# A change to a kernel

A Trainium2 kernel in raw Bass. Each change is traced through the code before it is run; then its result is given, and at the end why.

## The inputs

From the reference program:

~~~python
D_MODEL = 2048
BATCH = 1
SEQ = 256
DEPTH = 1
DEC_BATCH = 8
DEC_SEQ = 4
PAST_LEN = 2048
PAGE_SIZE = 128
GDN_HEADS = 8
GDN_DK = 128
GDN_DV = 128
GDN_CONV = 4
MLSTM_HEADS = 8
MLSTM_DK = 128
MLSTM_DV = 128
D_FF = 5632
FFN_CONV = 3
CHUNK = 64
EPS = 1e-6
GDN_QK = GDN_HEADS * GDN_DK
GDN_V = GDN_HEADS * GDN_DV
GDN_QKV = 2 * GDN_QK + GDN_V
ML_QK = MLSTM_HEADS * MLSTM_DK
ML_V = MLSTM_HEADS * MLSTM_DV
ML_QKV = 2 * ML_QK + ML_V
IN_SIZES = (GDN_QKV, GDN_V, GDN_HEADS, GDN_HEADS, ML_QKV, MLSTM_HEADS, MLSTM_HEADS, ML_V, D_MODEL, D_MODEL)
IN_COLS = sum(IN_SIZES)
kernel_name = 'hybrid_gdn_mlstm_convffn_step'
~~~

The reference program's inputs, by name, type and shape:

~~~text
x_prompt: float32 [1, 256, 2048]
x_sample: float32 [8, 4, 2048]
state_gdn_conv: float32 [1, 8, 3, 3072]
state_gdn_S: float32 [1, 8, 8, 128, 128]
state_ml_C: float32 [1, 8, 8, 128, 128]
state_ml_n: float32 [1, 8, 8, 128]
state_ml_m: float32 [1, 8, 8]
state_ffn_conv: float32 [1, 8, 2, 11264]
norm_mix_w: float32 [1, 2048]
w_in: float32 [1, 2048, 12320]
gdn_conv_w: float32 [1, 4, 3072]
gdn_A_log: float32 [1, 8]
gdn_dt_bias: float32 [1, 8]
gdn_norm_w: float32 [1, 128]
w_branch_a: float32 [1, 1024, 2048]
ml_b_i: float32 [1, 8]
ml_b_f: float32 [1, 8]
w_branch_b: float32 [1, 1024, 2048]
w_out: float32 [1, 2048, 2048]
norm_ffn_w: float32 [1, 2048]
w_up: float32 [1, 2048, 11264]
ffn_conv_w: float32 [1, 3, 11264]
w_down: float32 [1, 5632, 2048]
norm_final_w: float32 [2048]
~~~

## The kernel

This version passes the check below. Parts that the changes do not touch are left out, as marked.

~~~python
import itertools
import concourse.bass as bass
from concourse import mybir
from concourse.alu_op_type import AluOpType as ALU
from contextlib import ExitStack
P = 128
F32 = mybir.dt.float32
F32R = mybir.dt.float32r
ACT = mybir.ActivationFunctionType
EPS = 1e-6
NEG = -1e30
SIG_MIN = -40.0
# ... lines 13 to 21 left out
class Steps:
    def __init__(self, sem, names):
        self.sem, self.names, self.at = sem, names.split(), 0
        assert len(set(self.names)) == len(self.names)
    def done(self, name):
        assert self.names[self.at % len(self.names)] == name, (name, self.names[self.at % len(self.names)])
        self.at += 1
        return self.sem, 1
    def after(self, name, r=0):
        return self.sem, r * len(self.names) + self.names.index(name) + 1
    def before(self, r):
        return self.sem, r * len(self.names)
# ... lines 34 to 43 left out
def build(nc, a, o):
    D = a["w_in"].shape[1]
    KT = D // P
    TP = a["x_prompt"].shape[1]
    NB, L = a["x_sample"].shape[0], a["x_sample"].shape[1]
    TS = NB * L
    T = TP + TS
    CH = 128
    NCH = TP // CH
    H = a["state_gdn_S"].shape[2]
# ... lines 54 to 65 left out
    c_mf = c_mi + H
    c_mo = c_mf + H
    c_gate = c_mo + H * P
# ... lines 69 to 74 stand in the diff
    OLD = NB * GPAD
    NR = GPAD * (1 + NB)
    FOLD = NB * FPAD
    MR = 2 * T + TS + NB
# ... lines 79 to 85 left out
    g_scr = nc.dram_tensor("gdn_rows", [H, 3 * T], F32, kind="Internal").ap()
    m_scr = nc.dram_tensor("mlstm_rows", [H, MR], F32, kind="Internal").ap()
    q_gate, q_branch, q_out, q_ffn = 16, 24, 28, 32
# ... lines 89 to 95 stand in the diff
    with ctx:
        end = nc.sbuf_usable_end
        top = (nc.sbuf_base + 31) // 32 * 32
        def size_of(shape):
            n = 4
            for s in shape[1:]:
# ... lines 102 to 107 left out
            def put(self, name, shape, dt=F32):
                n = size_of(shape)
                assert self.at + n <= self.end, (name, self.at + n - self.end)
                t = nc.alloc_sbuf_tensor_at(name, shape, dt, offset=self.at)
                self.at += n
                return t
# ... lines 114 to 127 left out
        def tiles(name, at, n, dt=F32):
# ... lines 129 to 151 left out
        ident = mx.put("ident", [P, P])
        ones = mx.put("ones", [P, P])
        incl = mx.put("mask_chunk", [P, P])
        incl_s = mx.put("mask_seq", [TS, TS])
        lev = mx.put("mask_level", [P, NLEV, P])
# ... lines 157 to 160 left out
        cols = mx.put("token_cols", [P, 5, 3, H])
        nbeta = mx.put("minus_beta", [P, 3, H])
        wn = mx.put("norm_w", [P, 3, KT])
        wgn = mx.put("gdn_norm_w_t", [P, 1])
# ... lines 165 to 180 left out
        g_row, m_row = s1.put("gdn_rows_sb", [H, 3, T]), s1.put("mlstm_rows_sb", [H, MR])
        c_row, e_row = s1.put("c_row", [H, T]), s1.put("e_row", [H, T])
        b_row, mmx = s1.put("b_row", [H, T]), s1.put("m_max", [H, T])
        steps_g, steps_f, sw_row = (s1.put(n, [H, T]) for n in ("steps_g", "steps_f", "sw_row"))
# ... lines 185 to 188 left out
        e4, sw4 = s1c.put("e_sample_4", [H, P]), s1c.put("sw_sample_4", [H, P])
        sm_row, lin, spl = (s1c.put(n, [P, T]) for n in ("small_rows", "linear_rows", "softplus_rows"))
        s1c.at = s1c.end - size_of([H, 3, T])
        anew = s1c.put("anew", [H, 3, T])
        sx, sy = Region(b_gq, n_gq), Region(b_scr, n_scr)
        gq = [sx.put(f"gdn_qkv{i}", [P, 3, GW]) for i in range(2)]
        rn = sx.put("rn", [P, 2, T])
        sq_at = sx.at
        sq = sx.put("sq", [P, 2, T])
        sq_lo = nc.alloc_sbuf_tensor_at("sq_lo", [P, 2, T], F32R, offset=sq_at)
        qkv = sx.put("qkv", [P, 3, T])
        grow = sx.put("gdn_rows_b", [P, 3, T])
        s2 = Region(sx.at, 4 * TB)
        sq_hi = nc.alloc_sbuf_tensor_at("sq_hi", [P, 2, T], F32R, offset=sx.at + 2 * TB)
        dec, bd, nt0, psb = (sx.put(n, [P, T]) for n in ("decay", "beta_decay", "nt0", "p_sb"))
        cv = s2.put("conv_out", [P, 3 * GV])
        at_, nt1 = bd, dec
        handed = []
        for par, reg in enumerate((sx, sy)):
            kq = reg.put(f"ke_qe_{par}", [P, 2, T])
            ke, qe, pt = kq[:, 0], kq[:, 1], reg.put(f"pt_{par}", [P, T])
            kg, bv = (reg.put(f"{n}_{par}", [P, 3, P]) for n in ("kg", "bv"))
            xx = reg.put(f"x_xt_{par}", [P, 2, T])
# ... lines 212 to 218 stand in the diff
        vnm = sx.put("v_new_by_seq", [P, 2, P])
        zt = [sy.put(f"z{i}", [P, T]) for i in range(3)]
        S, rr = sy.put("S", [P, P]), sy.put("resid", [P, P])
        vn = [sy.put(f"v_new{i}", [P, P]) for i in range(2)]
        kqS, r_s, vn_s = sy.put("kq_S_parts", [P, P]), sy.put("resid_s", [P, P]), sy.put("v_new_s", [P, P])
        gout = sy.put("gdn_out", [P, T])
        sqo_at = sy.at
        rso = sy.put("rs_o", [P, T])
# ... lines 227 to 240 left out
        so = s8.put("sig_o", [P, T])
# ... lines 242 to 269 left out
        ps = ctx.enter_context(nc.psum_tensor("products", [P, 4, NG], F32))
        pm = ctx.enter_context(nc.psum_tensor("mixer", [P, 4, NG], F32))
        bo, bw, bu = pm[:, 3], ps[:, 2], ps[:, 3]
        S_BANKS = (bu, bw, pm[:, 1], bo)
        def sem(name):
            return ctx.enter_context(nc.semaphore(name))
# ... lines 276 to 287 left out
        FOURS = [" ".join(f"{{0}}{f}" for f in range(4 * g, 4 * g + 4)) for g in range(4)]
        st_a = Steps(sem("start_act"), " ".join(f"hi{f}" for f in range(KT)) + " "
                     + " ".join(f"sq{g} sx{g}" for g in range(4)) + " smhi0 smhi1 rln rexp smhi2 smhi3")
        st_d = Steps(sem("start_dve"), "nw " + " ".join(f"lo{f}" for f in range(KT))
                     + " sq0 sq1 sq2 sq3 cw nw2 ns old0 old1 s1 s2 diag smlo0 smlo1 smlo2 smlo3")
# ... lines 293 to 303 stand in the diff
        scan_d = Steps(sem("scan_dve"), "S0 R1 S1 rs sql go ss1 ss2 lo")
        scan_p = Steps(sem("scan_pool"), "vnm goz")
        scan_t = Steps(sem("scan_pe"), "T0 u0 k1 T1 ksS u1 trS TS oS nrm Ss")
        ma = Steps(sem("mlstm_act"), "d1 d2 kw0 kw1 kw2 v0 ct0 ct1 dh0 dh1 so1 so2 so3 cq abs cp hi")
# ... lines 308 to 315 stand in the diff
        br_a = Steps(sem("branch_act"), "sa0 sa1 sb0 sb1 hi0 hi1 sa2 sa3 sb2 sb3 hi2 hi3")
        pads_zero = sem("gdn_pads_zero")
        vt_ones, qws_zero, uu_zero = sem("vt_ones_set"), sem("mlstm_pads_zero"), sem("u_pads_zero")
        br_d = Steps(sem("branch_dve"), "s0 s1 lo0 lo1 s2 s3 lo2 lo3")
        ot_t = Steps(sem("out_pe"), "xs x0 x1 x2 x3")
        ox_a = Steps(sem("out_x_act"), "xs x0 x1 x2 x3")
# ... lines 322 to 324 left out
        n2_t, n2_a = Steps(sem("norm2_pe"), "w sum"), Steps(sem("norm2_act"), "ln exp")
        n2_d = Steps(sem("norm2_dve"), "w")
        up_t = Steps(sem("up_pe"), "old")
        up_d = Steps(sem("up_dve"), "og " + " ".join(f"g{m} gc{m}a gc{m}b" for m in range(4)) + " ov "
                     + " ".join(f"v{m} vc{m}a vc{m}b ac{m}a ac{m}b lo{m}" for m in range(4)))
        up_a = Steps(sem("up_act"), " ".join(f"g{m} sg{m}" for m in range(4)) + " "
# ... lines 331 to 335 left out
        fin_p = Steps(sem("final_pool"), " ".join(f"sq{f} add{f}" for f in range(KT - 1)) + " s4")
        y_t = Steps(sem("y_pe"), " ".join(f"t{f}" for f in range(KT - 1)) + " sum sums t15")
        y_a = Steps(sem("y_act"), "w0 ws0 " + " ".join(f"w{f} ws{f} r{f - 1}" + (" rs%d" % (f // 4 - 1) if f % 4 == 0 else "") for f in range(1, KT - 1))
# ... lines 339 to 341 left out
        def seqs(ap, step, lo, hi):
            return ap.rearrange("p (b s) -> p b s", s=step)[:, :, lo:hi]
        def seqs3(ap, step, lo, hi):
            return ap.rearrange("p t (b s) -> p t b s", s=step)[:, :, :, lo:hi]
        def spaced(ap, step):
            return bass.AP(tensor=ap.tensor, offset=ap.offset, ap=list(ap.ap)[:-1] + [[step, NB], [1, L]])
        def own(t):
            ap = t[:]
            return bass.AP(tensor=ap.tensor, offset=ap.offset, ap=[ap.ap[0], [TS + L, NB], [1, L]])
        def own_kq(s):
            ap = kqs[:]
# ... lines 353 to 358 stand in the diff
            return (zm[:, i + s * H] for s in range(4))
        def fourfold(ap):
            return ap.unsqueeze(1).to_broadcast([ap.shape[0], P // TS, TS])
        def in_four(ap):
            return ap.rearrange("p (r t) -> p r t", t=TS)
        def to_all(rows, i, n):
            return bass.AP(tensor=rows.tensor, offset=rows.offset + i * n, ap=[[0, P], [1, n]])
        def apart(eng):
# ... lines 367 to 384 left out
        def _(sp):
# ... lines 386 to 392 left out
            def columns(kind, i, s):
                return {"g": (s * H + i) * P if s < 3 else c_z + i * P,
                        "m": c_mqkv + (s * H + i) * P if s < 3 else c_mo + i * P,
                        "gate": c_gate + NG * i + s * P}[kind]
            for g in range(4):
                cc = slice(g * NG, (g + 1) * NG)
# ... lines 399 to 533 left out
        def _(pool):
            made = [0]
            def done(instruction):
                made[0] += 1
                instruction.then_inc(consts, 1)
                pool.wait_ge(consts, made[0])
            def keep(t, pattern, base, channel, fill=0.0, op=ALU.is_ge):
                done(pool.affine_select(out=t, in_=t, compare_op=op, fill=fill, base=base,
                                        pattern=pattern, channel_multiplier=channel))
            done(pool.memset(eps[:], EPS))
            done(pool.memset(ident[:], 0.0))
            keep(ident[:], [[-1, P]], 0, 1, 1.0, ALU.not_equal)
            done(pool.memset(ones[:], 1.0))
            for t in gq:
                done(pool.memset(t[:, :, 0:GPAD], 0.0))
            for m, n, b in ((incl, P, CH), (incl_s, TS, L)):
                done(pool.memset(m[:], 0.0))
# ... lines 551 to 563 stand in the diff
            done(pool.memset(seq2[:], 1.0))
            for r in range(NB // 2):
                part = seq2[r * TS:(r + 1) * TS]
                keep(part, [[-L, 2]], -2 * L * r, 1)
                keep(part, [[L, 2]], 2 * L * r + L - 1, -1)
# ... lines 569 to 583 left out
            for g in range(P // TS):
                rows, own_tokens = slice(g * TS, (g + 1) * TS), slice(2 * L * g, 2 * L * (g + 1))
# ... lines 586 to 588 left out
            def put_old(h):
                if h >= 2:
                    pool.wait_ge(*prep_d.after("cv23", h - 2))
                    pool.wait_ge(*prep_a.after("c2", h - 2))
                    pool.wait_ge(*prep_p.after("lb", h - 2))
# ... lines 594 to 596 left out
            def prepare(h):
                x4, kq, xx, ec, g = *handed[h % 2][:2], *handed[h % 2][-2:], gq[h % 2]
                yield 0
                pool.wait_ge(*in_place("g", h))
                if h:
                    pool.wait_ge(*prep_t.after("last", h - 1))
                pool.tensor_copy(g_last[:, 0:3 * GPAD].rearrange("p (t s) -> p t s", t=3), g[:, :, TP:TP + GPAD]).then_inc(*prep_p.done("la"))
                pool.tensor_copy(g_last[:, 3 * GPAD:].rearrange("p (t b s) -> p t b s", t=3, s=GPAD),
                                 seqs3(g[:, :, GPAD + TP:], GS, L, GS)).then_inc(*prep_p.done("lb"))
                yield 5
                pool.wait_ge(*prep_a.after("si2", h))
                pool.tensor_tensor(sq[:], qkv[:, 0:2], qkv[:, 0:2], ALU.mult).then_inc(*prep_p.done("sq"))
                pool.wait_ge(grow_in, 16 * (h + 1))
# ... lines 610 to 616 stand in the diff
                if h:
                    pool.wait_ge(*prep_t.after("trs", h - 1))
                pool.tensor_copy(in_four(k4[:]), fourfold(qkv[:, 1, TP:T])).then_inc(*prep_p.done("k4"))
                pool.wait_ge(*prep_d.after("qe", h))
                if h:
                    pool.wait_ge(*scan_t.after("ksS", h - 1))
                for s in range(2):
                    pool.tensor_copy(own_kq(s), kq[:, s, TP:T].rearrange("p (g h l) -> p g h l", h=2, l=L)).then_inc(*prep_p.done(f"kq{s}"))
# ... lines 625 to 627 left out
                pool.wait_ge(*prep_d.after("xt1s", h))
# ... lines 629 to 632 left out
                pool.tensor_copy(in_four(x4[0:TS]), fourfold(xx[0:TS, 1, TP:T])).then_inc(*prep_p.done("x4"))
            def scan(h):
# ... lines 635 to 642 left out
                pool.tensor_tensor(vnm[:], vn_s[:].unsqueeze(1).to_broadcast([P, 2, P]),
                                   seq2[:].unsqueeze(2).to_broadcast([P, 2, P]), ALU.mult).then_inc(*scan_p.done("vnm"))
# ... lines 645 to 722 left out
        def _(act):
# ... lines 724 to 733 left out
            def gates_rows():
                for g in range(4):
                    yield 3 + g
                    act.wait_ge(x_in[g], 48)
                    if g:
                        act.wait_ge(*st_a.after(f"sx{g - 1}"))
# ... lines 740 to 742 left out
                    nc.scalar.activation(squares[0][:, 0:P], xs4[:, g], ACT.Square,
                                         accum_out=ss_part[:, 2, g:g + 1]).then_inc(*st_a.done(f"sx{g}"))
                for b in range(4):
                    yield 8 + b
                    if b == 2:
                        act.wait_ge(consts, 1)
                        act.wait_ge(*st_t.after("r"))
                        nc.scalar.activation(r_tok[:], pm[:, 0, 0:T], ACT.Ln, bias=eps[:], scale=1.0 / D).then_inc(*st_a.done("rln"))
                        act.wait_ge(*st_a.after("rln"))
                        nc.scalar.activation(r_tok[:], r_tok[:], ACT.Exp, scale=-0.5).then_inc(*st_a.done("rexp"))
# ... lines 753 to 756 left out
                nc.scalar.activation(hcol[0:H, 3:4], hcol[0:H, 2:3], ACT.Exp).then_inc(*gate_a.done("expA"))
                act.wait_ge(*gate_d.after("lin"))
                nc.scalar.activation(spl[:], lin[:], ACT.Abs).then_inc(*gate_a.done("abs"))
                act.wait_ge(*gate_a.after("abs"))
                nc.scalar.activation(spl[:], spl[:], ACT.Exp, scale=-1.0).then_inc(*gate_a.done("exp"))
                act.wait_ge(*gate_a.after("exp"))
# ... lines 763 to 771 stand in the diff
                act.wait_ge(*gate_d.after("gl2"))
                nc.scalar.activation(in_four(e4[:]), fourfold(e_row[:, TP:T]), ACT.Exp).then_inc(*gate_a.done("er4"))
                act.wait_ge(*gate_a.after("er4"))
                nc.scalar.activation(e_row[:], e_row[:], ACT.Exp).then_inc(*gate_a.done("er"))
                yield 18
                act.wait_ge(grow_out, 16)
                act.dma_start(grow[:].rearrange("p r t -> p (r t)"), to_all(g_scr, 0, 3 * T)).then_inc(grow_in, 16)
                yield 35
                act.wait_ge(*gate_d.after("wi1"))
                nc.scalar.activation(m_row[:, 2 * T:2 * T + TS], m_row[:, 2 * T:2 * T + TS], ACT.Exp).then_inc(*gate_a.done("wi"))
                act.wait_ge(*gate_d.after("emt"))
                nc.scalar.activation(m_row[:, T:2 * T], m_row[:, T:2 * T], ACT.Exp, scale=-1.0).then_inc(*gate_a.done("emt"))
                act.wait_ge(*gate_d.after("fw"))
                nc.scalar.activation(m_row[:, 2 * T + TS:], m_row[:, 2 * T + TS:], ACT.Exp).then_inc(*gate_a.done("fw"))
                yield 37
                act.wait_ge(*gate_d.after("sw2"))
                nc.scalar.activation(sw_row[:], sw_row[:], ACT.Exp).then_inc(*gate_a.done("sw"))
                act.wait_ge(*gate_a.after("fw"))
# ... lines 790 to 792 left out
            def prepare(h):
                x4, kq, qe, ke, pt, kg, bv, xx, ec = handed[h % 2]
# ... lines 795 to 800 left out
                for t in range(3):
                    nc.scalar.activation(cv[:, t * GV:(t + 1) * GV], g[:, t, 0:GV], ACT.Copy,
                                         scale=gcw[:, 0, t * H + h:t * H + h + 1]).then_inc(*prep_a.done(f"c{t}"))
                yield 2
                act.wait_ge(*prep_t.after("last", h))
                act.wait_ge(lrow_out, 32 * h)
                nc.scalar.activation(g_lrow[:], pm[0:3 * NR, 0, 0:P], ACT.Copy).then_inc(*prep_a.done("lr"))
                act.wait_ge(*prep_a.after("lr", h))
# ... lines 809 to 811 left out
                              g_lrow[3 * GPAD:]).then_inc(lrow_out, 16)
                yield 3
# ... lines 814 to 820 stand in the diff
                nc.scalar.activation(zt[h % 3][:], zt[h % 3][:], ACT.Silu).then_inc(*prep_a.done("sz"))
                nc.scalar.preload_act_table_set(EXP_LN)
                yield 6
                act.wait_ge(*prep_p.after("sq", h))
                nc.scalar.activation(sq_hi[:], sq[:], ACT.Copy).then_inc(*prep_a.done("sqh"))
                yield 8
                act.wait_ge(*prep_d.after("d2", h))
                nc.scalar.activation(dec[:, 0:TP], dec[:, 0:TP], ACT.Exp).then_inc(*prep_a.done("d1"))
                nc.scalar.activation(dec[0:TS, TP:T], dec[0:TS, TP:T], ACT.Exp).then_inc(*prep_a.done("d2"))
                yield 9
                act.wait_ge(*prep_t.after("norm", h))
                act.wait_ge(*prep_p.after("sq", h))
                nc.scalar.activation(rn[:], pm[:, 0:2, 0:T], ACT.Ln, bias=eps[:]).then_inc(*prep_a.done("rn1"))
                act.wait_ge(*prep_a.after("rn1", h))
                nc.scalar.activation(rn[:], rn[:], ACT.Exp, scale=-0.5).then_inc(*prep_a.done("rn2"))
                yield 12
                act.wait_ge(*prep_t.after("tr", h))
                if h >= 2:
                    act.wait_ge(*scan_t.before(h - 1))
                for c in range(2):
                    nc.scalar.activation(kg[:, c], pm[:, 0, c * P:(c + 1) * P], ACT.Copy, scale=cols[:, 2, c, h:h + 1]).then_inc(*prep_a.done(f"kg{c}"))
                yield 14
                if h + 1 < H:
                    act.wait_ge(*prep_d.after("qe", h))
                    act.wait_ge(*prep_p.after("ec2", h))
                    act.dma_start(grow[:].rearrange("p r t -> p (r t)"), to_all(g_scr, h + 1, 3 * T)).then_inc(grow_in, 16)
                act.wait_ge(*prep_t.after("trs", h))
                nc.scalar.activation(kg[:, 2], pm[:, 1, 3 * P:], ACT.Copy, scale=cols[:, 2, 2, h:h + 1]).then_inc(*prep_a.done("kg2"))
                for l in LEVELS:
                    yield 2 * l + 13
# ... lines 851 to 860 stand in the diff
                nc.scalar.activation(vn[0][:], bw[:, 0:P], ACT.Copy).then_inc(*scan_a.done("vn0"))
            def scan(h):
# ... lines 863 to 877 left out
                nc.scalar.activation(sqo[:], bo[:, 0:T], ACT.Square).then_inc(*scan_a.done("sqo"))
                act.wait_ge(*scan_a.after("sqo", h))
                nc.scalar.activation(sqo_hi[:], sqo[:], ACT.Copy).then_inc(*scan_a.done("sqh"))
                yield 16
                act.wait_ge(*scan_t.after("nrm", h))
                nc.scalar.activation(rso[:], bw[:, 0:T], ACT.Ln, bias=eps[:], scale=1.0 / P).then_inc(*scan_a.done("rs1"))
                yield 17
                act.wait_ge(*scan_a.after("rs1", h))
                nc.scalar.activation(rso[:], rso[:], ACT.Exp, scale=-0.5).then_inc(*scan_a.done("rs2"))
# ... lines 887 to 989 left out
            with act.Fori(0, 4) as i:
# ... lines 991 to 996 left out
                def evacuate(m, done):
                    act.wait_ge(*freed(i + g_out, m))
                    nc.scalar.activation(one(f_hi, 4 * i + m), one(x2, 4 * i + m), ACT.Copy,
                                         scale=wn[:, 1, bass.ds(4 * i + m, 1)]).then_inc(*ot_a.done(f"hi{m}"))
# ... lines 1001 to 1014 left out
            for c, n in enumerate(CHUNKS):
                def up(i, last):
                    r = i + g0
                    def tap(dst, m, name, offset):
                        act.wait_ge(*freed(2 * i + (g + (offset > 0)), m))
                        nc.scalar.activation(dst[:, m], uu[:, m, 0:FV], ACT.Copy,
                                             scale=fcw[:, 0, bass.ds(4 * r + (m + offset), 1)]).then_inc(*up_a.done(f"{name}{m}"))
# ... lines 1022 to 1058 left out
                else:
# ... lines 1060 to 1068 left out
                    def rows(t):
# ... lines 1070 to 1090 left out
            for half in range(2):
                cc = slice(half * D // 2, (half + 1) * D // 2)
# ... lines 1093 to 1101 left out
        def _(dve):
            tt, tc, ts, stt = nc.vector.tensor_tensor, nc.vector.tensor_copy, nc.vector.tensor_scalar, nc.vector.scalar_tensor_tensor
            def step(steps, name, r=0):
                dve.wait_ge(*steps.after(name, r))
# ... lines 1106 to 1117 left out
            def g(name, instruction):
                instruction.then_inc(*gate_d.done(name))
                step(gate_d, name)
            def chunked(ap):
                return ap[..., 0:TP].rearrange("h (n t) -> h n t", t=CH)
            def seqd(ap):
                return ap[..., TP:T].rearrange("h (b t) -> h b t", t=L)
            def gates_rows():
# ... lines 1126 to 1142 left out
                tt(ss_pair[:], ss_part[:, :, 0:2], ss_part[:, :, 2:4], ALU.add).then_inc(*st_d.done("s1"))
                step(st_d, "s1")
                tt(ss_sum[:], ss_pair[:, :, 0], ss_pair[:, :, 1], ALU.add).then_inc(*st_d.done("s2"))
# ... lines 1146 to 1148 left out
                for b in range(4):
# ... lines 1150 to 1152 left out
                    tt(small_of(sm_lo, b), small_from(b), small_of(sm_hi, b).bitcast(F32), ALU.subtract).then_inc(*st_d.done(f"smlo{b}"))
# ... lines 1154 to 1156 left out
                scan_rows = nc.vector.tensor_tensor_scan
                g("smr", tt(sm_row[:], pm[:, 3, 0:T], r_tok[:], ALU.mult))
                g("lin", ts(lin[:], sm_row[:], hcol[:, 0:1], hcol[:, 1:2], ALU.add, ALU.mult))
                g("mi", tc(ig[:], lin[64:64 + H]))
                yield 15
                dve.wait_ge(*gate_a.after("ln"))
                g("sp", stt(spl[:], lin[:], 0.0, spl[:], ALU.max, ALU.add))
# ... lines 1164 to 1171 stand in the diff
                col_view = pm[:, 2, 0:9 * H].rearrange("p (q c h) -> p q c h", q=3, c=3)
                g("colsA", tc(cols[:, 0:3, 0:2], col_view[:, :, 0:2]))
                g("colsB", tc(cols[0:TS, 0:2, 2], col_view[0:TS, 0:2, 2]))
                g("colsE", tc(cols[:, 2, 2], col_view[:, 2, 2]))
                g("nbA", ts(nbeta[:, 0:2], cols[:, 1, 0:2], -1.0, None, ALU.mult))
                g("nbB", ts(nbeta[0:TS, 2], cols[0:TS, 1, 2], -1.0, None, ALU.mult))
# ... lines 1178 to 1209 left out
            def evacuate(t):
# ... lines 1211 to 1213 left out
                if kind == "g" and m < 3:
# ... lines 1215 to 1220 left out
                    to = gq[i % 2][:, m]
# ... lines 1222 to 1225 left out
                if kind == "g":
# ... lines 1227 to 1230 left out
                    to = zt[i % 3][:]
                elif kind == "m":
# ... lines 1233 to 1235 left out
                    to = one(zm, m * H + i)
                else:
# ... lines 1238 to 1243 left out
                    to = one(gates, 4 * i + m)
# ... lines 1245 to 1252 left out
            def prepare(h):
                x4, kq, qe, ke, pt, kg, bv, xx, ec = handed[h % 2]
                q_, k_, v_ = (qkv[:, t] for t in range(3))
                def d(name, instruction, then=False):
                    instruction.then_inc(*prep_d.done(name))
                    if then:
                        step(prep_d, name, h)
# ... lines 1260 to 1264 left out
                for j in range(1, GC):
# ... lines 1266 to 1269 left out
                    for t in range(3):
                        if j == 1:
                            dve.wait_ge(*prep_a.after(f"c{t}", h))
                        else:
                            step(prep_d, f"cv{t}{j - 1}", h)
                        c = cv[:, t * GV:(t + 1) * GV]
                        d(f"cv{t}{j}", stt(c, gq[h % 2][:, t, j:j + GV], gcw[:, j, t * H + h:t * H + h + 1], c, ALU.mult, ALU.add))
                yield 6
                dve.wait_ge(*prep_a.after("sqh", h))
                d("sql", tt(sq_lo[:], sq[:], sq_hi[:].bitcast(F32), ALU.subtract))
# ... lines 1280 to 1288 stand in the diff
                d("bd2", tt(bd[0:TS, TP:T], dec[0:TS, TP:T], grow[0:TS, 2, TP:T], ALU.mult))
                yield 10
                dve.wait_ge(*prep_a.after("rn2", h))
                dve.wait_ge(*prep_p.after("sq", h))
# ... lines 1293 to 1301 left out
                halves = [(P, slice(0, TP)), (TS, slice(TP, T))]
                def level(l, n):
                    return lev[:, l].unsqueeze(1).to_broadcast([P, 2, P]) if n == P else lev[0:TS, l, 0:TS]
                def part(t, n, cc):
                    return t[:, cc].rearrange("p (c t) -> p c t", c=2) if n == P else t[0:n, cc]
                dve.wait_ge(*prep_t.after("tr", h))
                for n, _, c in PARTS:
                    d(f"bv{c}", ts(bv[0:n, c], pm[0:n, 1, c * P:(c + 1) * P], cols[0:n, 1, c, h:h + 1], None, ALU.mult))
                dve.wait_ge(*prep_t.after("kk", h))
# ... lines 1311 to 1318 left out
                for (n, cc), name in zip(halves, ("xt0", "xt0s")):
                    d(name, tt(part(xx[:, 1], n, cc), eye(n), part(nt0, n, cc), ALU.subtract))
                yield 13
                step(prep_d, "xt0s", h)
                for (n, cc), name in zip(halves, ("x0", "x0s")):
                    d(name, nc.vector.transpose(xx[0:n, 0, cc], xx[0:n, 1, cc]))
                dve.wait_ge(*prep_t.after("kq", h))
# ... lines 1326 to 1343 stand in the diff
                    step(prep_d, f"xx{l}", h)
# ... lines 1345 to 1357 stand in the diff
                    instruction.then_inc(*scan_d.done(name))
                yield 1
# ... lines 1360 to 1367 left out
                d("S1", stt(S[:], S[:], ec[:, 1:2], bu[:, P:2 * P], ALU.mult, ALU.add))
                yield 9
                dve.wait_ge(*scan_t.after("trS", h))
                d("rs", stt(r_s[0:TS], bw[0:TS, 3 * P:], nbeta[0:TS, 2, h:h + 1], bv[0:TS, 2], ALU.mult, ALU.add))
                yield 15
                dve.wait_ge(*scan_a.after("sqh", h))
                d("sql", tt(sqo_lo[:], sqo[:], sqo_hi[:].bitcast(F32), ALU.subtract))
# ... lines 1375 to 1381 stand in the diff
                    for b in range(4 * k, 4 * k + 4):
                        last = stt(ss[:, b], ss[:, b], ec[:, NCH + b:NCH + b + 1], S_BANKS[b // 2][:, b % 2 * P:(b % 2 + 1) * P], ALU.mult, ALU.add)
# ... lines 1384 to 1386 left out
                d("lo", tt(one(go_lo, h), gout[:], one(go_hi, h).bitcast(F32), ALU.subtract))
# ... lines 1388 to 1397 left out
                def d(name, instruction):
                    instruction.then_inc(*md_.done(name))
# ... lines 1400 to 1508 left out
            for c, n in enumerate(CHUNKS):
# ... lines 1510 to 1571 left out
                else:
                    for i in range(4):
                        at = 4 * n * i
# ... lines 1575 to 1580 left out
            def scale(name, cc):
# ... lines 1582 to 1595 left out
        def _(pe):
# ... lines 1597 to 1616 left out
            def gates_rows():
# ... lines 1618 to 1637 left out
                for b in range(4):
                    yield 9 + b
                    pe.wait_ge(*st_d.after(f"smlo{b}"))
                    for k in range(4 * b, 4 * b + 4):
                        last = product(pm[:, 3, 0:T], sm_hi[:, k], sm_lo[:, k], h_hi[:, k], h_lo[:, k], k == 0, k == KT - 1)
# ... lines 1643 to 1651 stand in the diff
                            last = turn(bank[0:n, at0:at0 + H], in_, H)
# ... lines 1653 to 1662 stand in the diff
                yield 1
                pe.wait_ge(*prep_p.after("lb", h))
                pe.wait_ge(*prep_d.before(h))
                turn(pm[0:3 * NR, 0, 0:P], g_last[:], P).then_inc(*prep_t.done("last"))
                yield 9
                pe.wait_ge(*prep_d.after("sql", h))
                pe.wait_ge(*prep_a.after("lr", h))
                for t in range(2):
                    mm(pm[:, t, 0:T], ones[:].bitcast(F32R), sq_hi[:, t], start=True, stop=False)
                    last = mm(pm[:, t, 0:T], ones[:].bitcast(F32R), sq_lo[:, t], start=False, stop=True)
                last.then_inc(*prep_t.done("norm"))
# ... lines 1674 to 1680 stand in the diff
                    pe.wait_ge(*gate_d.after("nbB"))
                for n, t0, c in PARTS[:2]:
                    cc = slice(t0, t0 + n)
                    mm(pm[:, 2, cc], k_[:, cc], k_[:, cc], start=True, stop=True)
                pe.wait_ge(*prep_p.after("k4", h))
                mm(pm[:, 2, TP:TP + 2 * TS], k4[:], qkv[:, 0:2, TP:T], start=True, stop=True).then_inc(*prep_t.done("kk"))
                yield 13
                pe.wait_ge(*prep_a.after("kg1", h))
                for n, t0, c in PARTS[:2]:
                    cc = slice(t0, t0 + n)
                    last = mm(pm[:, 0, cc], k_[:, cc], q_[:, cc], start=True, stop=True)
                last.then_inc(*prep_t.done("kq"))
                yield 14
                pe.wait_ge(*prep_d.after("bv2", h))
                turn(pm[:, 1, 3 * P:], k4[:], P).then_inc(*prep_t.done("trs"))
# ... lines 1696 to 1733 stand in the diff
                pe.wait_ge(*scan_a.before(h))
                mm(bw[:, 0:P], xx[:, 1, c0], bv[:, 0], start=True, stop=True).then_inc(*scan_t.done("T0"))
                yield 1
                if h == 0:
                    pe.wait_ge(*gate_d.before(1))
                pe.wait_ge(*scan_a.after("vn0", h))
                mm(bo[:, c0], vn[0][:], pt[:, c0], start=True, stop=True)
# ... lines 1741 to 1743 left out
                mm(bw[:, P:2 * P], ke[:, c1], S[:], start=True, stop=True).then_inc(*scan_t.done("k1"))
                yield 5
                pe.wait_ge(*scan_d.after("R1", h))
                mm(bw[:, 2 * P:3 * P], xx[:, 1, c1], rr[:], start=True, stop=True).then_inc(*scan_t.done("T1"))
                yield 6
                pe.wait_ge(ss_in, 16 * (h + 1))
                pe.wait_ge(*prep_p.after("kq1", h))
# ... lines 1751 to 1933 left out
            for c, n in enumerate(CHUNKS):
# ... lines 1935 to 1971 left out
                else:
                    def turn_y(t):
# ... lines 1974 to 1981 left out
                        bank = pm[:, 2 + t % 2]
# ... lines 1983 to 1988 left out
                    def visits(i):
                        rows = last_rows(4 * c + i) if i < n else last_rows_p()
# ... lines 1991 to 2031 left out
    one = lambda n: (1, x[0]) + arrays[n].shape[2:]
# ... lines 2033 to 2038 left out
~~~

## The check

Each version is built for the chip and then run in the instruction-level simulator with its race detector on. The run must end, and the outputs must be finite and agree with the reference within bounds. A version can fail by a data race, a semaphore race, a deadlock, NaN or inf, wrong values, a read of memory that it has not written, or a refusal by the build. The simulator fills memory that was never written with NaN and refuses most reads of bytes that still belong to an earlier tile. The race detector takes semaphore waits and drains, with what follows from them, as order. Queue order serves between TensorE's matmuls and transposes, except in the row-tile case below; on another engine it does not order a compute instruction's write after an earlier compute instruction's read, whatever the distance. It also counts as data races, when nothing orders them, two engines on one PSUM bank and 32-partition quadrant, reads included; two matmuls from different row tiles of one tiling mode into one bank and quadrant; and two Pool instructions in which different Q7 cores both read or both write the same 16 partitions, the cores being counted from each operand's start partition. A wait on an engine's compute instruction covers its earlier compute instructions. Most reads of SBUF or PSUM bytes last written under another tensor's name are refused, padding included.

## Change 1, to the kernel above

~~~diff
--- before.py
+++ after.py
@@ -69,6 +69,7 @@
     assert (D, T, H, NCH, FT, GC, FC) == (2048, 288, 8, 2, 44, 4, 3) and c_gate + 2 * D == a["w_in"].shape[2]
     QSCALE = float(P) ** -0.5
     PARTS = [(P, 0, 0), (P, P, 1), (TS, TP, 2)]
+    GPARTS = [(P, P, 0), (P, 0, 1), (TS, TP, 2)]
     TB = T * 4
     NG = 512
     NLEV = 6
@@ -89,7 +90,7 @@
     g_gate, g_branch, g_out, g_ffn = 16, 24, 32, 36
     assert len(ORDER) == q_branch
     CHUNKS = [4, 4, 3]
-    N_CONST = 4 + 4 * 2 - 1 + 4 * 6 + 3 + 1 + 9 + 5 + 7 + 5 + 2
+    N_CONST = 4 + 4 * 2 - 1 + 2 + 4 * 6 + 3 + 1 + 9 + 5 + 7 + 5 + 2
     N_ALL = N_CONST + 3 + 2 * 4
     N_STORED, N_GROW, N_LROW = 4, 2 * H, 2 * H + 2 * sum(CHUNKS) + 4
     ctx = ExitStack()
@@ -212,7 +213,7 @@
             ec = reg.put(f"eg_last_{par}", [P, NCH + NB])
             x4 = reg.put(f"xt_sample_{par}", [P, P])
             handed.append((x4, kq, qe, ke, pt, kg, bv, xx, ec))
-        k4 = sx.put("k_sample_4", [P, P])
+        k4, incl_r = sx.put("k_sample_4", [P, P]), sx.put("mask_chunk_backwards", [P, P])
         at_end = Region(b_e + (2 * H - 1) * TB, TB)
         kqs = sx.put("kq_of_seq", [P, NB, TS])
         tok_k, tok_q = sx.put("token_of_k_row", [P, P]), at_end.put("token_of_q_row", [P, TS])
@@ -293,11 +294,11 @@
         st_t = Steps(sem("start_pe"), "norm " + " ".join(f"x{f}" for f in range(KT)) + " consts old r small0 small1 small2 small3")
         LEVELS = range(1, NLEV)
         old_p = Steps(sem("gdn_old_pool"), "put")
-        prep_a = Steps(sem("prep_act"), "c0 c1 c2 lr si1 si2 sz sqh d1 d2 rn1 rn2 kg0 kg1 kg2 psb1s "
+        prep_a = Steps(sem("prep_act"), "c0 c1 c2 lr si0 si1 si2 sz sqh d1 d2 rn1 rn2 kg0 kg1 kg2 psb1s "
                        + " ".join(f"psb{l}" for l in LEVELS) + " psb6")
         prep_d = Steps(sem("prep_dve"), " ".join(f"cv{t}{j}" for j in range(1, GC) for t in range(3))
                        + " sql d0 d1 d2 bd1 bd2 k q ke qe bv0 bv1 bv2 at1 at2 n0a n0b xt0 xt0s x0 x0s pt1 pt2 n1a n1b n2 xx1s xx1 xt1s xt1 "
-                       + " ".join(f"n{l + 1} xx{l} xt{l}" for l in LEVELS[1:-1]) + " xx5 xt5a xt5b xx6a xx6b")
+                       + " ".join(f"n{l + 1} xx{l} xt{l}" for l in LEVELS[1:-1]) + " xx5 xt5a xt5b xt5c xt5d xx6a xx6b")
         prep_p = Steps(sem("prep_pool"), "la lb sq ec1 ec2 k4 kq0 kq1 x4")
         prep_t = Steps(sem("prep_pe"), "last norm tr kk kq trs " + " ".join(f"p{l} xx{l}" for l in LEVELS) + " p6 xx6")
         scan_a = Steps(sem("scan_act"), "vn0 vn1 ks_s vn_s sqo sqh rs1 rs2 hi")
@@ -308,8 +309,8 @@
         md_ = Steps(sem("mlstm_dve"), "so D0 D0b D1 Ds pt1 pt2 qw prs prm sum dl0 dl1 C0 np ns ns2 mx rc h ho cs1 cs2 cs3 cs4 lo")
         mp = Steps(sem("mlstm_pool"), "kv4 km cs")
         mt = Steps(sem("mlstm_pe"), "ktr vtr kq ct0 ct1 num ns cq den so cp C")
-        gate_a = Steps(sem("gates_act"), "expA abs exp ln beta eG er4 er wi emt fw sw")
-        gate_d = Steps(sem("gates_dve"), "smr lin mi sp g G gl1 gl2 colsA colsB colsE nbA nbB lf b c mm1 mm2 bl1 bl2 ml1 ml2 "
+        gate_a = Steps(sem("gates_act"), "expA abs exp ln beta0 beta1 betas eG er4 er wi emt fw sw")
+        gate_d = Steps(sem("gates_dve"), "smr lin mi sp g Gn G0 G1 Gs gl1 gl2 colsA colsB colsE nbA nbB lf b c mm1 mm2 bl1 bl2 ml1 ml2 "
                        + "mnew negmx wi1 emt fw sw1 sw2 ksc4 ksc colsC colsD colsF")
         gate_t = Steps(sem("gates_pe"), "cols cols2")
         no_t, no_a = Steps(sem("n_pe"), "tr"), Steps(sem("n_act"), "s p")
@@ -353,6 +354,18 @@
             return bass.AP(tensor=ap.tensor, offset=ap.offset + 2 * L * s, ap=[ap.ap[0], [2 * TS, NB // 2], [TS + L, 2], [1, L]])
         def of_chunks(ap):
             return ap.rearrange("p (c t) -> p c t", c=NCH)
+        def backwards(ap):
+            return bass.AP(tensor=ap.tensor, offset=ap.offset + ap.shape[-1] - 1, ap=list(ap.ap)[:-1] + [[-1, ap.shape[-1]]])
+        def halves_of(t, at, apart, n):
+            return bass.AP(tensor=t.tensor, offset=t.offset + at, ap=[t.ap[0], [2 * n, P // (2 * n)], [apart, 2], [1, n]])
+        def rows_of(t, n):
+            return halves_of(t, 0, P + n, n)
+        def cols_of(t, n):
+            return halves_of(t, n, P - n, n)
+        def in_blocks(ap, n):
+            return ap.rearrange("p (b h t) -> p b h t", h=2, t=n)
+        GATE_PARTS = [("0", slice(P, TP), lambda ap: ap[:, 0:P]), ("1", slice(0, P), lambda ap: backwards(ap[:, P:TP])),
+                      ("s", slice(TP, T), lambda ap: ap[:, TP:T])]
         def one(t, i):
             return t[:, bass.ds(i, 1)].rearrange("p a t -> p (a t)")
         def m_tiles(i):
@@ -551,13 +564,17 @@
                 keep(m[:], [[1, n]], 0, -1, NEG)
                 view = m[:].rearrange("j (b t) -> j b t", t=b)
                 keep(view, [[-b, n // b], [0, b]], 0, 1, NEG)
+            done(pool.memset(incl_r[:], 0.0))
+            keep(incl_r[:], [[-1, P]], 0, 1, NEG)
             for k in range(NLEV):
-                s = 1 << k
-                done(pool.memset(lev[:, k], 0.0))
-                half = lev[:, k].rearrange("j (b h t) -> j b h t", h=2, t=s)[:, :, 1]
-                done(pool.memset(half, 1.0))
-                keep(half, [[-2 * s, P // (2 * s)], [0, s]], 0, 1)
-                keep(half, [[2 * s, P // (2 * s)], [0, s]], s - 1, -1)
+                n = 2 << k
+                done(pool.memset(lev[:, k], 1.0))
+                view = lev[:, k].rearrange("j (b t) -> j b t", t=n)
+                keep(view, [[-n, P // n], [0, n]], 0, 1)
+                keep(view, [[n, P // n], [0, n]], n - 1, -1)
+            for k in reversed(range(NLEV)):
+                inner = lev[:, k - 1] if k else ident[:]
+                done(pool.tensor_tensor(lev[:, k], lev[:, k], inner, ALU.subtract))
             done(pool.memset(seq[:], 1.0))
             keep(seq[:], [[-L, NB]], 0, 1)
             keep(seq[:], [[L, NB]], L - 1, -1)
@@ -610,7 +627,7 @@
                 if h >= 2:
                     pool.wait_ge(*scan_d.before(h - 1))
                     pool.wait_ge(*scan_p.before(h - 1))
-                pool.tensor_copy(ec[:, 0:NCH].unsqueeze(2), seqs(grow[:, 1, 0:TP], CH, CH - 1, CH)).then_inc(*prep_p.done("ec1"))
+                pool.tensor_copy(ec[:, 1:2], grow[:, 1, 0:1]).then_inc(*prep_p.done("ec1"))
                 pool.tensor_copy(ec[:, NCH:].unsqueeze(2), seqs(grow[:, 1, TP:T], L, L - 1, L)).then_inc(*prep_p.done("ec2"))
                 yield 11
                 pool.wait_ge(*prep_d.after("k", h))
@@ -763,9 +780,10 @@
                 nc.scalar.activation(spl[:], spl[:], ACT.Ln, bias=1.0).then_inc(*gate_a.done("ln"))
                 yield 15
                 act.wait_ge(*gate_d.after("sp"))
-                nc.scalar.activation(g_row[:, 2], spl[32:32 + H], ACT.Exp, scale=-1.0).then_inc(*gate_a.done("beta"))
+                for name, to, of in GATE_PARTS:
+                    nc.scalar.activation(g_row[:, 2, to], of(spl[32:32 + H]), ACT.Exp, scale=-1.0).then_inc(*gate_a.done(f"beta{name}"))
                 yield 16
-                act.wait_ge(*gate_d.after("G"))
+                act.wait_ge(*gate_d.after("Gs"))
                 nc.scalar.activation(g_row[:, 1], g_row[:, 0], ACT.Exp).then_inc(*gate_a.done("eG"))
                 act.wait_ge(*gate_a.after("eG"))
                 act.dma_start(g_scr, g_row[:].rearrange("h r t -> h (r t)")).then_inc(grow_out, 16)
@@ -814,7 +832,8 @@
                 nc.scalar.preload_act_table(ACT.Silu)
                 act.wait_ge(*prep_d.after("cv23", h))
                 cv3 = cv[:].rearrange("p (t g) -> p t g", t=3)
-                nc.scalar.activation(qkv[:, :, 0:TP], cv3[:, :, 0:TP], ACT.Silu).then_inc(*prep_a.done("si1"))
+                nc.scalar.activation(qkv[:, :, P:TP], cv3[:, :, 0:P], ACT.Silu).then_inc(*prep_a.done("si0"))
+                nc.scalar.activation(qkv[:, :, 0:P], backwards(cv3[:, :, P:TP]), ACT.Silu).then_inc(*prep_a.done("si1"))
                 nc.scalar.activation(qkv[:, :, TP:T].rearrange("p t (b s) -> p t b s", s=L), spaced(cv3[:, :, GPAD + TP:], GS),
                                      ACT.Silu).then_inc(*prep_a.done("si2"))
                 yield 4
@@ -851,10 +870,10 @@
                     act.wait_ge(*prep_t.after(f"p{l}", h))
                     if l == 1:
                         nc.scalar.activation(psb[0:TS, TP:T], pm[0:TS, 2, TP:T], ACT.Copy).then_inc(*prep_a.done("psb1s"))
-                    nc.scalar.activation(psb[:, 0:TP], pm[:, 2, 0:TP], ACT.Copy).then_inc(*prep_a.done(f"psb{l}"))
+                    nc.scalar.activation(psb[:, 0:P], pm[:, 2, 0:P], ACT.Copy).then_inc(*prep_a.done(f"psb{l}"))
                 yield 25
                 act.wait_ge(*prep_t.after("p6", h))
-                nc.scalar.activation(psb[64:P, 0:P], pm[64:P, 2, 0:P], ACT.Copy).then_inc(*prep_a.done("psb6"))
+                nc.scalar.activation(psb[:, 0:P], pm[:, 2, 0:P], ACT.Copy).then_inc(*prep_a.done("psb6"))
             def scan_begins(h):
                 yield 0
                 act.wait_ge(*scan_t.after("T0", h))
@@ -1164,8 +1183,11 @@
                 dve.wait_ge(*gate_a.after("expA"))
                 g("g", ts(steps_g[:], spl[0:H], hcol[0:H, 3:4], -1.0, ALU.mult, ALU.mult))
                 G = g_row[:, 0]
-                g("G", scan_rows(G, anew[:, 0], steps_g[:], 0.0, ALU.mult, ALU.add))
-                g("gl1", tt(chunked(e_row[:]), chunked(G)[..., CH - 1:].to_broadcast([H, NCH, CH]), chunked(G), ALU.subtract))
+                g("Gn", scan_rows(c_row[:], anew[:, 0], steps_g[:], 0.0, ALU.mult, ALU.add))
+                for name, to, of in GATE_PARTS:
+                    g(f"G{name}", tc(G[:, to], of(c_row[:])))
+                ends = bass.AP(tensor=G.tensor, offset=G.offset, ap=[G.ap[0], [TP - 1, NCH], [0, CH]])
+                g("gl1", tt(chunked(e_row[:]), ends, chunked(G), ALU.subtract))
                 g("gl2", tt(seqd(e_row[:]), seqd(G)[..., L - 1:].to_broadcast([H, NB, L]), seqd(G), ALU.subtract))
                 yield 20
                 dve.wait_ge(*gate_t.after("cols"))
@@ -1280,9 +1302,9 @@
                 yield 7
                 dve.wait_ge(grow_in, 16 * (h + 1))
                 dve.wait_ge(*prep_a.after("si2", h))
-                for n, t0, c in PARTS:
+                for n, t0, c in GPARTS:
                     d(f"d{c}", stt(dec[0:n, t0:t0 + n], grow[0:n, 0, t0:t0 + n], cols[0:n, 0, c, h:h + 1],
-                                   (incl if n == P else incl_s)[:], ALU.subtract, ALU.min))
+                                   (incl, incl_r, incl_s)[c][:], ALU.subtract, ALU.min))
                 yield 8
                 dve.wait_ge(*prep_a.after("d2", h))
                 d("bd1", tt(bd[:, 0:TP], dec[:, 0:TP], grow[:, 2, 0:TP], ALU.mult))
@@ -1326,18 +1348,19 @@
                 for (n, cc), name, bank in zip(halves, ("pt1", "pt2"), (0, 2)):
                     d(name, tt(pt[0:n, cc], pm[0:n, bank, cc], dec[0:n, cc], ALU.mult))
                 step(prep_d, "pt2", h)
-                for (n, cc), name in zip(halves, ("n1a", "n1b")):
-                    d(name, tt(part(nt1, n, cc), part(at_, n, cc), level(1, n), ALU.mult))
+                d("n1a", tt(in_blocks(nt1[:, 0:P], 2), rows_of(at_[:], 2), in_blocks(lev[:, 1], 2), ALU.mult))
+                d("n1b", tt(nt1[0:TS, TP:T], at_[0:TS, TP:T], lev[0:TS, 1, 0:TS], ALU.mult))
                 for l in LEVELS:
                     yield 2 * l + 13
                     if l < NLEV - 1:
                         nt = (nt0, nt1)[(l + 1) % 2]
-                        d(f"n{l + 1}", tt(part(nt, P, slice(0, TP)), part(at_, P, slice(0, TP)), level(l + 1, P), ALU.mult))
+                        d(f"n{l + 1}", tt(in_blocks(nt[:, 0:P], 2 << l), rows_of(at_[:], 2 << l), in_blocks(lev[:, l + 1], 2 << l), ALU.mult))
                     yield 2 * l + 14
                     dve.wait_ge(*prep_t.after(f"xx{l}", h))
                     if l == 1:
                         d("xx1s", tt(xx[0:TS, 0, TP:T], xx[0:TS, 0, TP:T], pm[0:TS, 0, TP:T], ALU.subtract))
-                    d(f"xx{l}", tt(xx[:, 0, 0:TP], xx[:, 0, 0:TP], pm[:, 0, 0:TP], ALU.subtract))
+                    x_l = cols_of(xx[:, 0], 1 << l)
+                    d(f"xx{l}", tt(x_l, x_l, in_blocks(pm[:, 0, 0:P], 1 << l), ALU.subtract))
                     if l == 1:
                         step(prep_d, "xx1s", h)
                         d("xt1s", nc.vector.transpose(xx[0:TS, 1, TP:T], xx[0:TS, 0, TP:T]))
@@ -1345,13 +1368,12 @@
                     if l < 5:
                         d(f"xt{l}", nc.vector.transpose(xx[:, 1, 0:TP], xx[:, 0, 0:TP]))
                     else:
-                        for b, name in ((0, "xt5a"), (64, "xt5b")):
-                            d(name, nc.vector.transpose(of_chunks(xx[b:b + 32, 1, 0:TP])[:, :, b + 32:b + 64],
-                                                        of_chunks(xx[b + 32:b + 64, 0, 0:TP])[:, :, b:b + 32]))
+                        for name, at0, i, j in (("a", P, 64, 96), ("b", 0, 32, 0), ("c", P, 0, 32), ("d", 0, 96, 64)):
+                            d(f"xt5{name}", nc.vector.transpose(xx[i:i + 32, 1, at0 + j:at0 + j + 32], xx[j:j + 32, 0, at0 + i:at0 + i + 32]))
                 yield 26
                 dve.wait_ge(*prep_t.after("xx6", h))
-                for c, name in enumerate(("xx6a", "xx6b")):
-                    d(name, ts(xx[0:64, 1, P * c + 64:P * c + P], pm[64 * c:64 * c + 64, 1, 64 * c:64 * c + 64], -1.0, None, ALU.mult))
+                d("xx6a", ts(xx[0:64, 1, P + 64:TP], pm[64:P, 1, 64:P], -1.0, None, ALU.mult))
+                d("xx6b", ts(xx[64:P, 1, 0:64], pm[0:64, 1, 0:64], -1.0, None, ALU.mult))
             def scan(h):
                 x4, kq, qe, ke, pt, kg, bv, xx, ec = handed[h % 2]
                 def d(name, instruction):
@@ -1375,7 +1397,9 @@
                 yield 18
                 dve.wait_ge(*scan_a.after("rs2", h))
                 dve.wait_ge(*scan_a.before(h))
-                d("go", stt(gout[:], bo[:, 0:T], wgn[:], rso[:], ALU.mult, ALU.mult))
+                for to, at in ((gout[:, 0:P], slice(P, TP)), (backwards(gout[:, P:TP]), slice(0, P)), (gout[:, TP:T], slice(TP, T))):
+                    last = stt(to, bo[:, at], wgn[:], rso[:, at], ALU.mult, ALU.mult)
+                d("go", last)
                 for k in range(2):
                     yield 20 + k
                     dve.wait_ge(*scan_t.after("Ss", h))
@@ -1643,9 +1667,9 @@
                     last.then_inc(*st_t.done(f"small{b}"))
                 yield 20
                 pe.wait_ge(consts, N_CONST)
-                def columns(bank, rows, last_4):
+                def columns(bank, parts, rows, last_4):
                     for q, t in enumerate(rows):
-                        for n, t0, c in PARTS:
+                        for n, t0, c in parts:
                             at0, in_ = (3 * q + c) * H, t[:, t0:t0 + n]
                             if c == 2 and q == len(rows) - 1:
                                 n, in_ = P, last_4
@@ -1653,10 +1677,10 @@
                     return last
                 pe.wait_ge(*gate_d.after("gl2"))
                 pe.wait_ge(*gate_a.after("er"))
-                columns(pm[:, 2], (g_row[:, 0], g_row[:, 2], e_row[:]), e4[:]).then_inc(*gate_t.done("cols"))
+                columns(pm[:, 2], GPARTS, (g_row[:, 0], g_row[:, 2], e_row[:]), e4[:]).then_inc(*gate_t.done("cols"))
                 yield 39
                 pe.wait_ge(*gate_d.after("ksc"))
-                columns(pm[:, 3], (c_row[:], sw_row[:]), sw4[:]).then_inc(*gate_t.done("cols2"))
+                columns(pm[:, 3], PARTS, (c_row[:], sw_row[:]), sw4[:]).then_inc(*gate_t.done("cols2"))
             def prepare(h):
                 x4, kq, qe, ke, pt, kg, bv, xx, ec = handed[h % 2]
                 q_, k_, v_ = (qkv[:, t] for t in range(3))
@@ -1674,7 +1698,7 @@
                 yield 12
                 pe.wait_ge(*prep_d.after("q", h))
                 for t, src in ((0, k_), (1, v_)):
-                    for n, t0, c in PARTS[:2 + t]:
+                    for n, t0, c in GPARTS[:2 + t]:
                         last = turn(pm[0:n, t, c * P:(c + 1) * P], src[:, t0:t0 + n], P)
                 last.then_inc(*prep_t.done("tr"))
                 if h == 0:
@@ -1696,38 +1720,33 @@
                 for l in LEVELS:
                     yield 2 * l + 13
                     nt = (nt0, nt1)[l % 2]
-                    parts = PARTS if l == 1 else PARTS[:2]
                     if l == 1:
                         pe.wait_ge(*prep_d.after("n1b", h))
                     else:
                         pe.wait_ge(*prep_d.after(f"xx{l - 1}", h))
-                    for n, t0, c in parts:
-                        cc = slice(t0, t0 + n)
-                        last = mm(pm[0:n, 2, cc], nt[0:n, cc], xx[0:n, 0, cc], start=True, stop=True)
-                    last.then_inc(*prep_t.done(f"p{l}"))
+                    if l == 1:
+                        mm(pm[0:TS, 2, TP:T], nt[0:TS, TP:T], xx[0:TS, 0, TP:T], start=True, stop=True)
+                    mm(pm[:, 2, 0:P], nt[:, 0:P], cols_of(xx[:, 0], 1 << l), start=True, stop=True).then_inc(*prep_t.done(f"p{l}"))
                     yield 2 * l + 14
                     pe.wait_ge(*prep_a.after(f"psb{l}", h))
                     if l > 1:
                         pe.wait_ge(*prep_d.after(f"xt{l - 1}", h))
-                    for n, t0, c in parts:
-                        cc = slice(t0, t0 + n)
-                        last = mm(pm[0:n, 0, cc], xx[0:n, 1, cc], psb[0:n, cc], start=True, stop=True)
-                    last.then_inc(*prep_t.done(f"xx{l}"))
+                    if l == 1:
+                        mm(pm[0:TS, 0, TP:T], xx[0:TS, 1, TP:T], psb[0:TS, TP:T], start=True, stop=True)
+                    mm(pm[:, 0, 0:P], rows_of(xx[:, 1], 1 << l), psb[:, 0:P], start=True, stop=True).then_inc(*prep_t.done(f"xx{l}"))
                 yield 25
                 pe.wait_ge(*prep_d.after("xx5", h))
-                for c in range(NCH):
-                    last = mm(pm[:, 2, 64 * c:64 * c + 64], at_[:, P * c:P * c + P], xx[:, 0, P * c:P * c + 64], start=True, stop=True)
-                last.then_inc(*prep_t.done("p6"))
+                mm(pm[:, 2, 0:P], rows_of(at_[:], 64), xx[:, 0, 64:192], start=True, stop=True).then_inc(*prep_t.done("p6"))
                 yield 26
                 pe.wait_ge(*prep_a.after("psb6", h))
                 pe.wait_ge(*prep_d.after("xt5b", h))
                 if h:
                     pe.wait_ge(*scan_d.after("ss2", h - 1))
-                mm(pm[:, 1, 0:P], psb[:, 0:P], of_chunks(xx[:, 1, 0:TP])[:, :, 64:], start=True, stop=True)\
+                mm(pm[:, 1, 0:P], psb[:, 0:P], rows_of(xx[:, 1], 64), start=True, stop=True)\
                     .then_inc(*prep_t.done("xx6"))
             def scan(h):
                 x4, kq, qe, ke, pt, kg, bv, xx, ec = handed[h % 2]
-                c0, c1 = slice(0, P), slice(P, TP)
+                c0, c1 = slice(P, TP), slice(0, P)
                 yield 0
                 pe.wait_ge(*prep_d.after("xx6b", h))
                 pe.wait_ge(*scan_d.before(h))
~~~

### Trace

1. Inventory, in diff order.
- GPARTS puts time chunk 0 in columns P:TP and chunk 1, reversed, in 0:P.
- N_CONST gains 2. `incl_r` (512 bytes per partition) joins region sx.
- Step lists gain si0, beta0/beta1/betas, Gn/G0/G1/Gs, xt5c/xt5d.
- New helpers: backwards, halves_of, rows_of, cols_of, in_blocks, GATE_PARTS.
- Pool: masks `incl_r` and `lev`, and a smaller `ec1`.
- ACT: beta in three parts, the eG wait, si0/si1, the psb{l} width and the psb6 rows.
- DVE: Gn and copies, `ends`, the dec masks, n/xx/xt5/xx6 updates, three writes for go.
- PE: the columns order, tr, p{l}, xx{l}, p6, xx6, and c0/c1 swapped in scan.

2. Constant count. `incl_r` has a memset and a keep, so 2. Each level formerly cost memset, memset, keep, keep = 4. It now costs memset, keep, keep = 3 plus one tensor_tensor, and 4*6 stands. The total matches `+ 2`.

3. Mask contents. `lev[k]` becomes block-diagonal of size 2<<k. The subtraction runs k = 5..0, so each `lev[:, k - 1]` is still raw when it is subtracted; k = 0 subtracts ident. The result is both off-diagonal halves of each block. `incl_r` keeps j - t >= 0, the causal side under reversal. Each `done` makes Pool wait on its own instruction, which orders these in-place operations.

4. Is incl_r ready before d1? DVE's colsA follows `dve.wait_ge(*gate_t.after("cols"))`, and PE's cols follow `pe.wait_ge(consts, N_CONST)`. That chain covers it. sx's size is not printed, so the space sum cannot be formed; `put` asserts it.

5. Gate rows. Gn scans in time order into `c_row`, then G0 takes times 0:128 to columns 128:256. G1 takes 128:256 reversed to 0:128: `backwards` starts at offset +127 with step -1. Gs keeps TP:T. Each `g(...)` waits for itself, so the later "c" write of c_row follows these reads. `ends` reads G at elements 0 and 255, the last times of reversed chunk 1 and of forward chunk 0. The names follow GATE_PARTS order, so the asserts hold. ACT waits Gs before eG, and the three beta writes are earlier on ACT than the eG instruction it waits for before the DMA.

6. Column tables. `columns(pm[:, 2], GPARTS, ...)` puts columns P:TP in c = 0 and 0:P in c = 1, matching dec's `cols[0:n, 0, c, h:h + 1]`. The tr turns use GPARTS too, so kg and bv of chunk 1 have reversed rows. The mLSTM tables use PARTS on later-written rows in natural order.

7. Silu. qkv[:, :, P:TP] takes cv3 0:128, and qkv[:, :, 0:P] takes cv3 128:256 reversed. si2 is last and its waiters cover both others. The steps si0, si1, si2 are done in list order.

8. Level l = 1, s = 2. `rows_of(at_[:], 2)` reads, per block of 4, columns 4b..4b+1 (reversed chunk) and 128+4b+2..128+4b+3 (forward). In nt1, columns m of first halves hold reversed entries with k in the second half; second-half columns hold forward entries with k in the first half. `cols_of(xx[:, 0], 2)` reads 4b+2..4b+3 and 128+4b..128+4b+1. Can the two chunks mix? Row m of a first half needs X_forward[k second, column first], which is still zero since X is block-diagonal of size 2. The converse is zero likewise, so psb carries no cross terms.

9. xx1 product. `rows_of(xx[:, 1], 2)` gives output rows of X_reversed for first halves and X_forward for second halves. The output lines up with `x_l`, so the subtraction fills exactly the off-diagonal halves. The same argument holds at l = 3 (s = 8) and l = 5 (s = 32). These patterns have partition plus three free dims, as several existing operands do.

10. Ordering in the loop. p1 waits n1b, which follows `step(prep_d, "pt2", h)`, so bank 2 and dec are free of their DVE reads. p{l} waits xx{l-1}, which DVE issued after n{l}. n3 overwrites nt1 after DVE has waited PE's xx1, later than p1. psb{l} is rewritten only after p{l}, behind DVE's xx{l-1} and so behind PE's earlier read. At l = 1 the small matmul is issued first and the full one increments; the Trainium skill's TensorE page says matmuls complete in program order, so psb1s is covered.

11. Level 5 transposes. a: rows 64:96, columns 224:256, from rows 96:128, columns 192:224. b: rows 32:64, columns 0:32, from rows 0:32, columns 32:64. c and d write columns 160:192 and 64:96. Suspicion: PE's xx6 waits only xt5b. It reads columns 0:64 and 192:256, touched by a and b alone. Scan reads c and d after `prep_d.after("xx6b", h)`, later on the same engine, so the short wait is harmless.

12. p6. The stationary is at_ columns 0:64 and 192:256, unmasked; moving is xx 64:192. The wanted quadrants see zero extra terms, because X_R[first, second] and X_F[second, first] are still zero. The cross quadrants hold finite garbage, all written by psb6. In xx6, garbage rows 64:128 of psb columns 0:64 meet XT_R[64:128, 0:64] = 0. That block is zero until xx6b, and xt4's 32x32 transposes left it zero. The forward case mirrors it.

13. xx6a takes pm[64:128, 64:128] into xx[0:64, 192:256], and xx6b takes pm[0:64, 0:64] into xx[64:128, 0:64]. Both are the transposed updates with the proper sign. DVE waits xx6 before writing bytes that PE read.

14. Scan. c0 = P:TP pairs with bv[:, 0], c1 = 0:P with reversed bv[:, 1], kg1 and nbeta. S1 uses ec[:, 1:2], copied from grow[:, 1, 0:1], the reversed chunk's last time. Does anything read ec[:, 0]? The T0 step uses no S, which suggests a zero start; the S0 line is left out.

15. Output. go writes gout 0:P from bo P:TP, gout P:TP backwards from bo 0:P, then samples. The ranges are disjoint and the last increments, so goz and lo see natural order. rso has the same packed order as bo.

16. Weighing. No certain fault is found. The riskiest new access is xx6's read of xx[:, 1] with only xt5b waited, closed by columns 0:64 and 192:256 belonging to a and b. The remaining doubts are unseen: an ec[:, 0] reader, and sx's room. The forecast is that the version should pass.

Verdict before the run: it passes the check (chance of passing: 84 in 100).

### Result

The version was refused by the build.

~~~text
AssertionError: matmul: the stationary operand (lhsT) lowers to [[576, 128], [4, 32], [130, 2], [1, 2]], which must be a [K, M] pattern with exactly one free dimension (got 4 dims including the partition dim); slice or rearrange lhsT so its free dims merge (the compiler back end: "RHS AP can only have one free dimension")
  line 1872, in _: front(pe, weights, [Lane(0, gates_rows())] + [Lane(PREP_AT[h], prepare(h)) for h in range(H)]
  line 389, in front: lane.upto(slot)
  line 40, in upto: self.due = next(self.work, None)
  line 1736, in prepare: mm(pm[:, 0, 0:P], rows_of(xx[:, 1], 1 << l), psb[:, 0:P], start=True, stop=True).then_inc(*prep_t.done(f"xx{l}"))
~~~

## Trying a fix

The message is about the stationary operand: a matmul accepts one free dimension there, and `rows_of(xx[:, 1], 1 << l)` has three. Its 576 is the partition row and 128 the partitions; [4, 32], [130, 2], [1, 2] are 32 blocks, two halves P + 2 apart, and runs of two, so l = 1. The changed xx{l} line sets it off. Step 9 judged that operand by its count of dimensions alone. The new p6 has the same slip: `rows_of(at_[:], 64)` keeps [192, 2], [1, 64]. A repair needs whole chunks as stationary operands and 128 streamed columns in all. Since psb is block-diagonal below p6, each chunk's X may multiply just its own columns. Letting `cols_of` run halves outermost makes those columns 0:64 and 64:128, so neither psb nor the output needs strides; the DVE view follows.

~~~diff
--- before.py
+++ after.py
@@ -362,5 +362,5 @@
             return halves_of(t, 0, P + n, n)
         def cols_of(t, n):
-            return halves_of(t, n, P - n, n)
+            return bass.AP(tensor=t.tensor, offset=t.offset + n, ap=[t.ap[0], [P - n, 2], [2 * n, P // (2 * n)], [1, n]])
         def in_blocks(ap, n):
             return ap.rearrange("p (b h t) -> p b h t", h=2, t=n)
@@ -1361,5 +1361,5 @@
                         d("xx1s", tt(xx[0:TS, 0, TP:T], xx[0:TS, 0, TP:T], pm[0:TS, 0, TP:T], ALU.subtract))
                     x_l = cols_of(xx[:, 0], 1 << l)
-                    d(f"xx{l}", tt(x_l, x_l, in_blocks(pm[:, 0, 0:P], 1 << l), ALU.subtract))
+                    d(f"xx{l}", tt(x_l, x_l, pm[:, 0, 0:P].rearrange("p (h b t) -> p h b t", h=2, t=1 << l), ALU.subtract))
                     if l == 1:
                         step(prep_d, "xx1s", h)
@@ -1734,8 +1734,13 @@
                     if l == 1:
                         mm(pm[0:TS, 0, TP:T], xx[0:TS, 1, TP:T], psb[0:TS, TP:T], start=True, stop=True)
-                    mm(pm[:, 0, 0:P], rows_of(xx[:, 1], 1 << l), psb[:, 0:P], start=True, stop=True).then_inc(*prep_t.done(f"xx{l}"))
+                    for c in range(NCH):
+                        cc = slice(64 * c, 64 * c + 64)
+                        last = mm(pm[:, 0, cc], xx[:, 1, P * c:P * c + P], psb[:, cc], start=True, stop=True)
+                    last.then_inc(*prep_t.done(f"xx{l}"))
                 yield 25
                 pe.wait_ge(*prep_d.after("xx5", h))
-                mm(pm[:, 2, 0:P], rows_of(at_[:], 64), xx[:, 0, 64:192], start=True, stop=True).then_inc(*prep_t.done("p6"))
+                for c in range(NCH):
+                    last = mm(pm[:, 2, 64 * c:64 * c + 64], at_[:, P * c:P * c + P], xx[:, 0, 64 * c + 64:64 * c + 128], start=True, stop=True)
+                last.then_inc(*prep_t.done("p6"))
                 yield 26
                 pe.wait_ge(*prep_a.after("psb6", h))
~~~

Both refused stationary operands become contiguous 128-column slices. The second matmul of each pair increments, so step counts and waits stand, and no space is added. In p6 the unwanted quadrants hold finite values that xx6 multiplies by zero blocks or leaves unread. In the xx{l} products the other half's rows get zero because psb has no cross blocks. The remaining risk is a second fault behind the build stop, such as the backwards operands or a left-out reader of `ec[:, 0]`. Chance of passing: 77 in 100.

The patched version passed the check.

The pass confirms that whole-chunk stationary operands, the `(h b t)` order and the split p6 work together; no hunk was tested alone, and the patched version was not run on a chip. The patch cures the fault and adds no wait. It gives up the single 128-column matmul in each xx{l} for l = 1 to 5 and in p6: each becomes two of 64 columns. `rows_of` in xx6 is the moving operand and needs no mending. Three sentences before the run need correction. Only the xx{l} operand was refused: the build stopped there, before it reached p6, whose operand breaks the same rule by its printed steps. Whole chunks are one repair and not the only one: a packed copy, as `nt[:, 0:P]` is, also has one free dimension. The matmul of xx6 reads all of `psb`; what the unwanted quadrants give with blocks that are not zero lands in output quadrants that `xx6a` and `xx6b` do not take.

## Why change 1 failed

The rule comes from the message: the stationary operand of a matmul must lower to one free dimension. Two neighbouring pairs with counts above 1 merge only where the outer step equals the inner step times its count, which the step between the halves in `rows_of` never does. The moving `cols_of` operand of `p1` was built earlier without complaint. Before the change, plain column slices of one chunk, as in `xx[0:n, 1, cc]` and `at_[:, P * c:P * c + P]`, kept these lines legal.

On a chip. The build refuses this version, so no program exists and nothing reaches a chip.

The trace in hindsight. Step 9 went wrong at "These patterns have partition plus three free dims, as several existing operands do." It never asked which matmul role the operand plays. The old level loop had plain slices as stationary operands, `nt[0:n, cc]` and `xx[0:n, 1, cc]`, while the old `of_chunks(xx[:, 1, 0:TP])[:, :, 64:]` stood in the moving position. The diff showed that contrast.

Step 12 repeated the gap. It described the p6 stationary operand as columns 0:64 and 192:256 and went straight to the values, without asking whether two separate runs can form one stationary operand. Its zero blocks do hold, and the patched version relies on them, as it relies on the absence of cross terms found in step 8.

Step 16 then ranked the short `xt5b` wait as the riskiest access and found no certain fault. No step tested matmul operand legality by position.

To carry over. When a change hands a matmul a strided or gathered view, write out its step and count pairs and merge them by position: this builder requires the stationary operand to reduce to one free dimension, while it let a moving operand with three through.
